# A change to a kernel

A Trainium2 kernel in Tile. Each change is traced through the code before it is run; then its result is given, and at the end why.

## The inputs

From the reference program:

~~~python
D_MODEL = 1024
BATCH = 1
SEQ = 2048
DEPTH = 1
PLE_DIM = 256
MIX_WIDTH = D_MODEL
MLA_WIDTH = MIX_WIDTH // 2
CONV_WIDTH = MIX_WIDTH - MLA_WIDTH
N_HEADS = 8
V_HEAD_DIM = MLA_WIDTH // N_HEADS
QK_NOPE_DIM = 64
QK_ROPE_DIM = 32
Q_LORA = 3 * D_MODEL // 8
KV_LORA = D_MODEL // 4
CONV_K = 3
CONV_GROUPS = 8
N_GROUPS = 4
EXPERTS_PER_GROUP = 8
N_EXPERTS = N_GROUPS * EXPERTS_PER_GROUP
TOP_K = 2
EXPERT_FF = D_MODEL // 2
ROPE_BASE = 10000.0
EPS = 1e-6
Q_BLOCK = 128
MOE_BLOCK = 128
IN_SPLITS = (Q_LORA, KV_LORA, QK_ROPE_DIM, CONV_WIDTH, CONV_WIDTH, CONV_WIDTH)
IN_COLS = sum(IN_SPLITS)
kernel_name = "hybrid_mla_shortconv_hmoe_ple"
~~~

The reference program's inputs, by name, type and shape:

~~~text
x: float32 [1, 2048, 1024]
p: float32 [1, 1, 2048, 256]
positions: int32 [1, 2048]
attn_norm_g: float32 [1, 1024]
w_in: float32 [1, 1024, 2208]
q_norm_g: float32 [1, 384]
w_uq: float32 [1, 384, 8, 96]
kv_norm_g: float32 [1, 256]
w_ukv: float32 [1, 256, 8, 128]
conv_w: float32 [1, 3, 1, 512]
w_out: float32 [1, 1024, 1024]
moe_norm_g: float32 [1, 1024]
w_group_router: float32 [1, 1024, 4]
b_group_router: float32 [1, 4]
w_expert_router: float32 [1, 1024, 32]
b_expert_router: float32 [1, 32]
w_gate: float32 [1, 32, 1024, 512]
w_up: float32 [1, 32, 1024, 512]
w_down: float32 [1, 32, 512, 1024]
ple_norm_g: float32 [1, 1024]
w_ple_gate: float32 [1, 1024, 1024]
b_ple_gate: float32 [1, 1024]
w_ple_proj: float32 [1, 256, 1024]
final_norm_g: float32 [1024]
~~~

## The kernel

This version passes the check below. Parts that the changes do not touch are left out, as marked.

~~~python
import math
from contextlib import ExitStack
import numpy as np
import concourse.bass as bass
import concourse.tile as tile
from concourse import mybir
from concourse._compat import with_exitstack
F32 = mybir.dt.float32
F32R = mybir.dt.float32r
BF = mybir.dt.bfloat16
I32 = mybir.dt.int32
AF = mybir.ActivationFunctionType
OP = mybir.AluOpType
AX = mybir.AxisListType
PSUM = bass.MemoryType.PSUM
DRAM = bass.MemoryType.DRAM
S, D = 2048, 1024
NT = S // 128
NG = 4
KD = D // 128
# ... lines 21 to 23 left out
NGR, EPG = 4, 8
E, FF = 32, 512
PD = 256
EPS = 1e-6
R1 = E * 128
R2 = R1 + E * 64
FAR = 192
NRAW, NSPLIT = 12, 10
UNITS = 8 + 2 + 12 * E + 2 + 8
NOV = 32
SKIP = 65536
LATE = 6
def row_bc(ap, n):
    return bass.AP(tensor=ap.tensor, offset=ap.offset, ap=[[0, 128], [1, n]])
class Kernel:
    def __init__(self, ctx, tc, a, out):
        self.ctx, self.tc, self.nc, self.a, self.out = ctx, tc, tc.nc, a, out
    def pool(self, st, name, bufs, **kw):
        return st.enter_context(self.tc.tile_pool(name=name, bufs=bufs, reuse_waits="tile", **kw))
    def split(self, hi, lo, src, lo_eng=None):
        nc = self.nc
        nc.scalar.activation(hi, src, AF.Copy)
        (lo_eng or nc.vector).tensor_tensor(lo, src, hi.bitcast(F32), op=OP.subtract)
    def mm3(self, ps, terms, start=True, stop=True):
        mm, n = self.nc.tensor.matmul, len(terms)
        for i, (ah, al, bh, bl) in enumerate(terms):
            mm(ps, ah, bh, start=(start and i == 0), stop=False)
            mm(ps, ah, bl, start=False, stop=False)
            mm(ps, al, bh, start=False, stop=(stop and i == n - 1))
# ... lines 53 to 74 stand in the diff
        self.cp = ctx.enter_context(tc.tile_pool(name="const", bufs=1))
        self.dram = ctx.enter_context(tc.tile_pool(name="scratch", bufs=1, space=DRAM))
        self.constants()
        d = self.dram
        self.qd = [d.tile([128, NG, 2, 512], F32, name=f"qd{p}") for p in range(H // 2)]
        self.qrd = [d.tile([4, RD, NG, 2, 512], F32, name=f"qrd{r}") for r in range(H // 4)]
        self.kd = [d.tile([128, NG, 2, 512], F32, name=f"kd{p}") for p in range(H // 2)]
        self.krd = d.tile([RD, NG, 2, 512], F32, name="krd")
        self.vd = d.tile([NT, 128, H, 2, 64], F32, name="vd")
        self.ocd = d.tile([128, 4, S], F32, name="ocd")
        self.od = [d.tile([128, S], F32, name=f"od{p}") for p in range(H // 2)]
        self.rd = d.tile([H, NG, 512], F32, name="rd")
        self.hd = d.tile([S, D], F32, name="hd")
        self.xnd = d.tile([S, D], F32, name="xnd")
        self.ppd = d.tile([S, D], F32, name="ppd")
        self.lst = d.tile([R2, 1], I32, name="lst")
        self.yd = d.tile([R2, D], F32, name="yd")
        self.lst2 = d.tile([NOV * 128, 1], I32, name="lst2")
        self.yd2 = d.tile([NOV * 128, D], F32, name="yd2")
# ... lines 94 to 97 left out
        with ExitStack() as st:
# ... lines 99 to 107 left out
            for _ in range(2):
# ... lines 109 to 111 left out
    def constants(self):
        nc, cp = self.nc, self.cp
        self.ident = cp.tile([128, 128], F32, name="ident")
        nc.gpsimd.memset(self.ident, 1.0)
        nc.gpsimd.affine_select(out=self.ident, in_=self.ident, compare_op=OP.is_equal, fill=0.0,
                                base=0, pattern=[[-1, 128]], channel_multiplier=1)
        self.identb = cp.tile([128, 128], BF, name="identb")
        nc.gpsimd.tensor_copy(self.identb, self.ident)
        self.maskb = cp.tile([128, 128], BF, name="maskb")
        nc.gpsimd.memset(self.maskb, 0.0)
        nc.gpsimd.affine_select(out=self.maskb, in_=self.maskb, compare_op=OP.is_ge, fill=-1e30,
                                base=0, pattern=[[-1, 128]], channel_multiplier=1)
        self.ones = cp.tile([128, 128], F32, name="ones")
        nc.gpsimd.memset(self.ones, 1.0)
    def project(self, st):
# ... lines 127 to 131 left out
        cp = self.pool(st, "p_const", 1)
        wk = self.pool(st, "p_wk", 2)
        lat = self.pool(st, "p_lat", 1)
        pst = self.pool(st, "p_pst", 2, space=PSUM)
        psm = self.pool(st, "p_psm", 6, space=PSUM)
        f512 = lambda name, dt=F32: wk.tile([128, 512], dt, name=name, tag="f", bufs=6)
        res = {}
        gbc = cp.tile([128, D], F32, name="gbc")
# ... lines 140 to 150 left out
        def x_norm(g):
            step = 1 if g == 0 else 4
            for t0 in range(0, 4, step):
                ss = wk.tile([128, step], F32, name="ss")
                for t in range(t0, t0 + step):
                    sq = wk.tile([128, D], BF, name="sq", tag="f", bufs=6)
# ... lines 157 to 161 left out
        def x_tiles():
            res["xh"] = xt1.tile([128, KD, 512], F32R, name="xh")
            res["xl"] = xt1.tile([128, KD, 512], F32R, name="xl")
        def x_trans(t):
            ts = slice(t * 128, t * 128 + 128)
            for kk in range(0, KD, 4):
                ps = pst.tile([128, 4, 128], F32, name="tr")
# ... lines 169 to 178 left out
        rp = cp.tile([1, 3, 128], F32, name="rp")
# ... lines 180 to 194 left out
            pc = pst.tile([128, 512], F32, name="tr")
# ... lines 196 to 235 left out
            ps = psm.tile([128, 512], F32, name="mm")
# ... lines 237 to 265 left out
            pc = pst.tile([128, 512], F32, name="tr")
# ... lines 267 to 279 left out
                rb = psm.tile([128, 512], F32, name="mm")
# ... lines 281 to 292 left out
            ps = psm.tile([128, 512], F32, name="mm")
# ... lines 294 to 300 left out
            ps = psm.tile([128, 512], F32, name="mm")
# ... lines 302 to 325 left out
            ps = psm.tile([128, 512], F32, name="mm")
# ... lines 327 to 348 left out
            ps = psm.tile([128, 512], F32, name="mm")
# ... lines 350 to 357 left out
            ps = psm.tile([128, H, 64], F32, name="mm")
# ... lines 359 to 405 left out
        for _ in range(3):
# ... lines 407 to 427 left out
    def attention(self, st):
# ... lines 429 to 435 left out
        wk = self.pool(st, "a_wk", 2)
        pss = self.pool(st, "a_pss", 5, space=PSUM)
        pst = self.pool(st, "a_pst", 2, space=PSUM)
        pso = self.pool(st, "a_pso", 1, space=PSUM)
        mm = nc.tensor.matmul
        heads, groups, exps, qs_ = {}, {}, [], {}
        def load_k(h, c):
            hd = heads.setdefault(h, dict(k={}, a0=64 if h % 2 else 0, b0=0 if h % 2 else 64))
# ... lines 444 to 456 left out
        def scores(h, g, qi, c):
            if c == 0 and qi == 0:
# ... lines 459 to 467 left out
                G = groups[h, g] = dict(pt={}, q=qs_.pop((h, g)))
# ... lines 469 to 472 left out
            G = groups[h, g]
# ... lines 474 to 495 left out
        def exp(G, qi, j, s, nm):
            nc.scalar.activation(G["P"][qi][:, j * 512:j * 512 + s.shape[1]], s, AF.Exp, bias=nm,
                                 accum_out=G["rs"][:, qi, j:j + 1])
        def transpose(h, g, jq, qi):
            G = groups[h, g]
            if qi == 0:
                G["pt"][jq] = tp.tile([128, 2, 4, 512], F32R, name="pt")
            pt = G["pt"][jq]
            n = 4 if jq < g else qi + 1
            ps = pst.tile([128, 4, 128], F32, name="tr")
            for jj in range(n):
                j = jq * 4 + jj
                nc.tensor.transpose(ps[:, jj], G["P"][qi][:, j * 128:j * 128 + 128], self.ident)
            qs = slice(qi * 128, qi * 128 + 128)
            self.split(pt[:, 0, :n, qs], pt[:, 1, :n, qs], ps[:, :n])
        def values(h, g, jq, jj):
            G = groups[h, g]
# ... lines 513 to 521 left out
        def sums(h, g):
            sm = groups[h, g]["sm"] = wk.tile([128, 4], F32, name="sm")
            nc.vector.tensor_reduce(sm, groups[h, g]["rs"][:, :, :g + 1], axis=AX.X, op=OP.add)
            nc.vector.reciprocal(sm, sm)
        def sums_row(h, g):
            G, a0 = groups[h, g], heads[h]["a0"]
            nc.gpsimd.dma_start(self.rd[h, g].rearrange("(a b) -> b a", b=128), G["sm"])
            rb = G["rb"] = wk.tile([128, 512], F32, name="rb")
            nc.gpsimd.dma_start(rb[a0:a0 + 64], self.rd[h, g].unsqueeze(0).to_broadcast([64, 512]))
        def normalise(h, g):
            G, a0, b0 = groups[h, g], heads[h]["a0"], heads[h]["b0"]
            av, A = G["av"], slice(a0, a0 + 64)
            lo = wk.tile([128, 512], F32, name="lo")
            o = wk.tile([128, 512], F32, name="o")
            nc.scalar.activation(lo[A], av[b0:b0 + 64], AF.Copy)
            nc.scalar.activation(o[A], av[A], AF.Copy)
            nc.gpsimd.tensor_tensor(o[A], o[A], lo[A], op=OP.add)
            nc.gpsimd.tensor_tensor(o[A], o[A], G["rb"][A], op=OP.mult)
            nc.gpsimd.dma_start(self.od[h // 2][A, g * 512:g * 512 + 512], o[A])
# ... lines 541 to 546 left out
        st.enter_context(tc.manual_schedule())
        nought = wk.tile([128, 256], F32, name="nought", bufs=1)
        nc.gpsimd.memset(nought, 0.0)
        def clear(r):
            nc.gpsimd.dma_start(self.yd[r:r + 512].rearrange("(p a) (b c) -> p (a b) c", p=128, c=256),
                                nought.unsqueeze(1).to_broadcast([128, 16, 256]))
# ... lines 553 to 556 left out
        for n in range(len(s_seq) + lag_v):
            if exps:
                exp(*exps.pop(0))
# ... lines 560 to 568 left out
    def ring(self, st):
        p = self.pool(st, "raws", 1, side="right")
        self.raws = [p.tile([128, D], F32, name=f"raw{i}") for i in range(NRAW)]
        p = self.pool(st, "ring", 1)
        self.units = [(p.tile([128, D], F32R, name=f"uh{i}"), p.tile([128, D], F32R, name=f"ul{i}"))
                      for i in range(NSPLIT)]
        self.rp = self.pool(st, "rt", 1)
        self.nload = self.nsplit = 0
    def load_unit(self, src):
        raw = self.raws[self.nload % NRAW]
        self.nload += 1
        self.nc.sync.dma_start(raw if len(src.shape) == 2 else raw.rearrange("p (k f) -> p k f", k=src.shape[1]), src)
    def split_unit(self, scale=None, pool=False):
        nc = self.nc
        raw = self.raws[self.nsplit % NRAW]
        uh, ul = self.units[self.nsplit % NSPLIT]
        self.nsplit += 1
        if scale is None:
            self.split(uh, ul, raw, nc.gpsimd if pool else None)
        else:
            nc.scalar.activation(uh, raw, AF.Copy, scale=scale)
            nc.vector.scalar_tensor_tensor(ul, raw, scale, uh.bitcast(F32), op0=OP.mult, op1=OP.subtract)
        return uh, ul
    def next_unit(self, pool=False):
        k = self.nsplit - 12 - 12 * E
        self.split_unit(self.gcol[:, k:k + 1] if k >= 0 else None, pool)
# ... lines 595 to 714 stand in the diff
            bc = lambda ap, shape: ap.to_broadcast([128] + shape)
            lgG = lg[:, T, :NGR]
# ... lines 717 to 786 stand in the diff
                        out=self.lst, out_offset=bass.IndirectOffsetOnAxis(ap=si[:, s, t:t + 1], axis=0),
                        in_=self.tok[:, t0 + t:t0 + t + 1], in_offset=None,
                        bounds_check=R2 - 1, oob_is_err=False)
# ... lines 790 to 836 stand in the diff
        self.cnt = rp.tile([1, E], I32, name="cnt")
        V.tensor_copy(self.cnt, run[0:1])
        nb, nbi = rp.tile([128, E], F32, name="nb"), rp.tile([128, E], I32, name="nbi")
        V.tensor_scalar(nb, run, 127.0 - FAR, 0.0, op0=OP.add, op1=OP.max)
        V.tensor_copy(nbi, nb)
        V.tensor_scalar(nbi, nbi, 7, None, op0=OP.logical_shift_right)
        V.tensor_copy(nb, nbi)
        nov = self.rt.tile([1, 1], F32, name="nov")
        V.tensor_reduce(nov, nb[0:1], axis=AX.X, op=OP.add)
        self.nov = rp.tile([1, 1], I32, name="novi")
        V.tensor_copy(self.nov, nov)
        near = rp.tile([128, 2, NT], F32, name="near")
        V.tensor_scalar(near, r12, float(FAR), None, op0=OP.is_lt)
        V.tensor_tensor(self.slot, self.slot, near, op=OP.mult)
        self.slot_i = rp.tile([128, 2, NT], I32, name="slot_i")
        V.tensor_copy(self.slot_i, self.slot)
# ... lines 853 to 862 stand in the diff
        if keep:
            self.ple[t] = keep.tile([128, 2, 128], F32, name=f"pt{t}")
            nc.scalar.activation(self.ple[t], ps, AF.Copy)
        else:
            self.ple[t] = (wk.tile([128, 2, 128], F32R, name="ph", tag="oh"),
                           wk.tile([128, 2, 128], F32R, name="pl", tag="ol"))
            self.split(*self.ple[t], ps)
    def ple_mult(self, wk, t, pss, tag="h"):
        nc = self.nc
        ph, pl = self.ple.pop(t)
        pp = wk.tile([128, D], F32, name="pp", tag=tag, bufs=3 if tag == "pp" else 2)
        for f in range(2):
            fs = slice(f * 512, f * 512 + 512)
# ... lines 876 to 884 stand in the diff
                src = (row_bc(a["b_ple_gate"], D), row_bc(a["final_norm_g"], D), self.hd[0:128],
                       self.hd[128:256])[self.nload - UNITS]
            elif i == E:
                src = a["w_ple_proj"][0, j * 128:j * 128 + 128] if j < 2 else a["w_ple_gate"][0, j * 128 - 256:j * 128 - 128]
            elif k == 0:
                src = a["w_gate"][0, i, u * 256:u * 256 + 256].rearrange("(k p) f -> p k f", p=128)
            elif k == 1:
                f, r = divmod(u, 2)
                src = a["w_up"][0, i, r * 512:r * 512 + 512, f * 256:f * 256 + 256].rearrange("(k p) f -> p k f", p=128)
            else:
                src = a["w_down"][0, i, u * 128:u * 128 + 128]
            self.load_unit(src)
    def expert_tiles(self):
        nc = self.nc
        self.est = ExitStack()
        cp = self.pool(self.est, "e_x", 1)
        self.idx = cp.tile([128, E], I32, name="idx")
        self.idx1 = cp.tile([64, E], I32, name="idx1")
        self.xT = [self.xt_pair(cp, 0)]
        self.xg = [[cp.tile([n, D], F32, name=f"xg{r}{i}") for i in range(2)] for r, n in enumerate((128, 64))]
        for r in range(2):
            for x in self.xg[r]:
                nc.scalar.activation(x.rearrange("p (a b) -> p a b", b=128),
                                     self.ones[:x.shape[0]].unsqueeze(1).to_broadcast([x.shape[0], KD, 128]),
                                     AF.Copy, scale=0.0)
    def xt_pair(self, p, i):
        return [p.tile([128, KD, 128], F32R, name=f"{n}{i}") for n in ("xh", "xl")]
    def gather(self, e, r):
        self.nc.gpsimd.indirect_dma_start(
            out=self.xg[r][e % 2], out_offset=None, in_=self.xnd,
            in_offset=bass.IndirectOffsetOnAxis(ap=(self.idx, self.idx1)[r][:, e:e + 1], axis=0),
            bounds_check=S - 1, oob_is_err=False)
    def trans(self, e, kk, pst):
        xh, xl = self.xT[e % 2]
        ps = pst.tile([128, 4, 128], F32, name="tr")
        for k in range(4):
            self.nc.tensor.transpose(ps[:, k], self.xg[0][e % 2][:, (kk + k) * 128:(kk + k) * 128 + 128], self.ident)
        self.split(xh[:, kk:kk + 4], xl[:, kk:kk + 4], ps)
    def load_counts(self):
        load = lambda ap, m, why: self.nc.values_load(ap, min_val=0, max_val=m, skip_runtime_bounds_check_because=why)
        self.counts = [load(self.cnt[:, e:e + 1], S, "a count of tokens") for e in range(E)]
        self.novv = load(self.nov[:, 0:1], NOV, "a count of blocks")
    def experts(self, st):
        tc, nc = self.tc, self.nc
        V, mm = nc.vector, nc.tensor.matmul
        self.xT.append(self.xt_pair(self.pool(self.est, "e_x1", 1), 1))
        wk = self.pool(st, "e_wk", 2)
        self.pst = self.pool(st, "e_pst", 2, space=PSUM)
        psm = self.pool(st, "e_psm", 1, space=PSUM)
        self.banks = [psm.tile([128, 512], F32, name=f"bank{i}") for i in range(6)]
        def half(ps, n, out=None):
            lo = wk.tile([64, 512], F32, name="lo", bufs=1)
            r = wk.tile([64, 256], F32, name="sum", bufs=1) if out is None else out
            nc.scalar.activation(lo[:, :n], ps[64:128, :n], AF.Copy)
            V.tensor_tensor(r[:, :n], ps[0:64, :n], lo[:, :n], op=OP.add)
            return r
        def block(e, more):
            xh, xl = self.xT[e % 2]
            pg, pg1, pu, pu1 = self.banks[0], self.banks[1], self.banks[2::2], self.banks[3::2]
            ys, y1 = self.banks[2:4], self.banks[4:6]
            unit = lambda j: self.units[(10 + 12 * e + j) % NSPLIT]
            hh = wk.tile([128, 4, 128], F32R, name="hh", bufs=1)
            hl = wk.tile([128, 4, 128], F32R, name="hl", bufs=1)
            if more:
                xs = wk.tile([128, KD, 2, 64], F32R, name="xs", bufs=1)
                hs = wk.tile([128, 4, 2, 64], F32R, name="hs", bufs=1)
            def free(pool=False):
                self.next_unit(pool)
            def prods(j, r):
                uh, ul = unit(j)
                if j < 4:
                    n, ks, nk, out = 512, (2 * j, 2 * j + 1), KD, [(pg, pg1)[r]]
                elif j < 8:
                    f, i = divmod(j - 4, 2)
                    n, ks, nk, out = 256, range(4 * i, 4 * i + 4), KD, [(pu, pu1)[r][f]]
                else:
                    n, ks, nk, out = 512, (j - 8, j - 8), 4, (ys, y1)[r]
                for i, k in enumerate(ks):
                    ps = out[i % len(out)][:, :n]
                    wh, wl = uh[:, i * n:i * n + n], ul[:, i * n:i * n + n]
                    if r:
                        s = xs[:, k] if j < 8 else hs[:, k]
                        mm(ps, s, wh, start=k == 0, stop=False)
                        mm(ps, s, wl, start=False, stop=k == nk - 1)
                    else:
                        s = (xh[:, k], xl[:, k]) if j < 8 else (hh[:, k], hl[:, k])
                        self.mm3(ps, [(*s, wh, wl)], start=k == 0, stop=k == nk - 1)
            def hidden(f, r):
                fs = slice(f * 256, f * 256 + 256)
                if r:
                    u = half(pu1[f], 256)[:, :256]
                    V.tensor_tensor(u, u, sl1[:, fs], op=OP.mult)
                else:
                    u = wk.tile([128, 256], F32, name="u", bufs=1)
# ... lines 979 to 982 left out
                ps = self.pst.tile([128, 4, 128], F32, name="tr")[:, :2, :n]
# ... lines 984 to 990 left out
            def store(r):
                y = wk.tile([128, D], F32, name="y", tag="h")
                for f in range(2):
                    fs = slice(f * 512, f * 512 + 512)
# ... lines 995 to 1003 left out
            def first(j):
                prods(j, 0)
                if j == 3:
                    nc.scalar.activation(sl, pg, AF.Silu)
                if j in (5, 7):
                    U[j] = hidden((j - 5) // 2, 0)
                if j in (6, 8):
                    hidden_trans((j - 6) // 2, 0, U[j - 1])
                if j in (8, 9) and e + 1 < E:
                    self.trans(e + 1, 4 * (j - 8), self.pst)
                if j == 11:
                    store(0)
# ... lines 1016 to 1029 left out
                ps = self.pst.tile([128, KD, 64], F32, name="tr")
# ... lines 1031 to 1057 left out
    def far_experts(self, st):
        tc, nc, a = self.tc, self.nc, self.a
        V = nc.vector
        nov = self.novv
        wk = self.pool(st, "g_wk", 1)
        pst = self.pool(st, "g_pst", 2, space=PSUM)
        psm = self.pool(st, "g_psm", 1, space=PSUM)
        banks = [psm.tile([128, 512], F32, name=f"bank{i}") for i in range(4)]
        nb, a12, r12, near = self.route_kept
# ... lines 1067 to 1079 left out
            base = wk.tile([128, E], F32, name="base")
# ... lines 1081 to 1115 left out
                    ps = pst.tile([128, 4, 128], F32, name="tr")
# ... lines 1117 to 1133 left out
                ps = pst.tile([128, 4, 128], F32, name="tr")
# ... lines 1135 to 1161 left out
        V = nc.vector
        wk = self.pool(st, "f_wk", 2)
        psm = self.pool(st, "f_psm", 5, space=PSUM)
        pst = self.pool(st, "f_pst", 3, space=PSUM)
        wg = [self.units[(12 + 12 * E + k) % NSPLIT] for k in range(KD)]
        raw = [self.raws[(UNITS + i) % NRAW] for i in range(NRAW)]
        bp, gf, hs, ys = raw[0], raw[1], raw[2:8], raw[8:12]
        st.enter_context(tc.manual_schedule())
        T = {}
        def load(t):
            d = T[t] = dict(h=hs[t % 6], y=[])
            if t > 1:
                nc.sync.dma_start(d["h"], self.hd[t * 128:t * 128 + 128])
            for s in range(2):
                y = ys[(2 * t + s) % 4]
                nc.gpsimd.indirect_dma_start(out=y, out_offset=None, in_=self.yd,
                                             in_offset=bass.IndirectOffsetOnAxis(ap=self.slot_i[:, s, t:t + 1], axis=0))
                d["y"].append(y)
# ... lines 1180 to 1183 left out
            T[t]["xn"] = wk.tile([128, D], F32, name="xn")
            nc.scalar.activation(T[t]["xn"], h, AF.Square, accum_out=ss)
        def norm(t, r):
            nc.scalar.activation(T[t]["xn"], T[t]["h"], AF.Copy, scale=r)
        def trans(t, kk):
            d = T[t]
            if kk == 0:
                d["x"] = (wk.tile([128, KD, 128], F32R, name="xh"), wk.tile([128, KD, 128], F32R, name="xl"))
            ps = pst.tile([128, 4, 128], F32, name="tr")
            for k in range(4):
                nc.tensor.transpose(ps[:, k], d["xn"][:, (kk + k) * 128:(kk + k) * 128 + 128], self.ident)
            self.split(d["x"][0][:, kk:kk + 4], d["x"][1][:, kk:kk + 4], ps)
# ... lines 1196 to 1198 left out
                d["ps"] = [psm.tile([128, 512], F32, name="mm") for _ in range(2)]
# ... lines 1200 to 1210 left out
                V.tensor_tensor(z[:, fs], d["ps"][f], bp[:, fs], op=OP.add)
# ... lines 1212 to 1219 left out
        ssum = lambda: wk.tile([128, 2], F32, name="ss", bufs=3)
# ... lines 1221 to 1223 left out
            self.ple_mult(wk, NT - LATE + j, [psm.tile([128, 512], F32, name="mm") for _ in range(2)], "pp")
        self.ple_w = [self.units[(10 + 12 * E + k) % NSPLIT] for k in range(2)]
# ... lines 1226 to 1230 left out
        ss = ssum()
# ... lines 1232 to 1238 left out
        ss = ssum()
# ... lines 1240 to 1280 left out
        d, ss = T[t], ssum()
        z, pp = wk.tile([128, D], F32, name="z", bufs=3), d["pp"]
        halves = [slice(f * 512, f * 512 + 512) for f in range(2)]
        for f, fs in enumerate(halves):
            V.tensor_tensor(z[:, fs], d["ps"][f], bp[:, fs], op=OP.add)
# ... lines 1286 to 1291 left out
        for f, fs in enumerate(halves):
# ... lines 1293 to 1301 left out
def kernel(**inputs):
# ... lines 1303 to 1306 left out
    for name in _INS:
        a = np.ascontiguousarray(inputs[name])
        arrays[f"in_{name}_dram"] = a
        args.append(nc.dram_tensor(f"in_{name}_dram", a.shape, mybir.dt.from_np(a.dtype), kind="ExternalInput").ap())
    outs = []
    for i, (shape, dtype) in enumerate(_OUTS):
        dt = mybir.dt.from_np(np.dtype(dtype))
        outs.append(nc.dram_tensor(f"out_{i}_dram", shape, dt, kind="ExternalOutput").ap())
# ... lines 1315 to 1318 left out
~~~

## The check

Each version is built for the chip and then run in the instruction-level simulator with its race detector on. The run must end, and the outputs must be finite and agree with the reference within bounds. A version can fail by a data race, a semaphore race, a deadlock, NaN or inf, wrong values, a read of memory that it has not written, or a refusal by the build. The simulator fills memory that was never written with NaN and refuses most reads of bytes that still belong to an earlier tile. Tile gives a tile its slot at its first write; tiles of one tag take their slots in the order in which the code first writes them, while other ready work may be reordered; a deadlock over slots is found when the kernel is built. The race detector takes semaphore waits and drains, with what follows from them, as order. Queue order serves between TensorE's matmuls and transposes, except in the row-tile case below; on another engine it does not order a compute instruction's write after an earlier compute instruction's read, whatever the distance. It also counts as data races, when nothing orders them, two engines on one PSUM bank and 32-partition quadrant, reads included; two matmuls from different row tiles of one tiling mode into one bank and quadrant; and two Pool instructions in which different Q7 cores both read or both write the same 16 partitions, the cores being counted from each operand's start partition. A wait on an engine's compute instruction covers its earlier compute instructions. Most reads of SBUF or PSUM bytes last written under another tensor's name are refused, padding included.

## Change 1, to the kernel above

~~~diff
--- before.py
+++ after.py
@@ -53,22 +53,25 @@
     def acc(self, ps, prods):
         for i, (l, r) in enumerate(prods):
             self.nc.tensor.matmul(ps, l, r, start=i == 0, stop=i == len(prods) - 1)
-    def rsqrt(self, pool, r, v):
+    def rsqrt(self, pool, r, v, between=lambda: None):
         nc = self.nc
         t = pool.tile([128, r.shape[1]], F32, name="rsq_t", bufs=2)
         ri = r.bitcast(I32)
         nc.vector.tensor_scalar(ri, v.bitcast(I32), 1, None, op0=OP.logical_shift_right)
         nc.vector.tensor_scalar(ri, ri, -1.0, float(0x5F3759DF), op0=OP.mult, op1=OP.add)
         for _ in range(3):
+            between()
             nc.vector.scalar_tensor_tensor(t, r, -0.5, r, op0=OP.mult, op1=OP.mult)
+            between()
             nc.vector.tensor_tensor(t, t, v, op=OP.mult)
+            between()
             nc.vector.scalar_tensor_tensor(r, t, 1.5, r, op0=OP.add, op1=OP.mult)
-    def rms(self, pool, ss, n):
+    def rms(self, pool, ss, n, between=lambda: None):
         w = ss.shape[1]
         r = pool.tile([128, w], F32, name="rms_r", bufs=3)
         v = pool.tile([128, w], F32, name="rms_v", bufs=2)
         self.nc.vector.tensor_scalar(v, ss, 1.0 / n, EPS, op0=OP.mult, op1=OP.add)
-        self.rsqrt(pool, r, v)
+        self.rsqrt(pool, r, v, between)
         return r
     def build(self):
         ctx, tc = self.ctx, self.tc
@@ -595,120 +598,116 @@
         self.unit_loads()
     def mix_out(self, st):
         tc, nc, a = self.tc, self.nc, self.a
-        mm = nc.tensor.matmul
+        mm, V = nc.tensor.matmul, nc.vector
         self.rt = self.pool(st, "m_rt", 1, side="right")
         wk = self.pool(st, "m_wk", 2, side="right")
         sx = ExitStack()
         cp = self.pool(sx, "m_const", 1)
         xk = self.pool(sx, "m_x", 1)
-        psm = self.pool(st, "m_psm", 5, space=PSUM)
-        pst = self.pool(st, "m_pst", 3, space=PSUM)
+        psm = self.pool(st, "m_psm", 4, space=PSUM)
+        pst = self.pool(st, "m_pst", 4, space=PSUM)
         rp = self.rp
+        NL = NGR + E
         kts = [4, 5, 6, 7, 0, 1, 2, 3]
-        wo = {}
-        loads = {}
-        def load(t):
+        wo, os, hs, xns, lts, self.ple = {}, {}, {}, {}, {}, {}
+        st.enter_context(tc.manual_schedule())
+        def load_o(t):
             ts = slice(t * 128, t * 128 + 128)
-            o = wk.tile([128, 8, 128], F32, name="o", bufs=1)
+            o = os[t] = wk.tile([128, 8, 128], F32, name="o", bufs=1)
             nc.sync.dma_start(o[:, 4:8], self.ocd[:, :, ts])
             for p in range(4):
                 nc.sync.dma_start(o[:, p], self.od[p][:, ts])
-            x = xk.tile([128, D], F32, name="x")
-            nc.sync.dma_start(x, a["x"][0, ts])
-            loads[t] = (o, x)
-        load(0)
+        def load_h(t):
+            hs[t] = wk.tile([128, D], F32, name="h")
+            nc.sync.dma_start(hs[t], a["x"][0, t * 128:t * 128 + 128])
+        def split_o(t, part, eng=None):
+            if part:
+                os[t] = (os[t], wk.tile([128, 8, 128], F32R, name="oh"), wk.tile([128, 8, 128], F32R, name="ol"))
+            o, oh, ol = os[t]
+            ks = slice(4 * part, 4 * part + 4)
+            self.split(oh[:, ks], ol[:, ks], o[:, ks], eng)
         for kt in kts:
             self.load_unit(a["w_out"][0, kt * 128:kt * 128 + 128])
-        for kt in kts:
-            wo[kt] = self.split_unit()
+        load_o(0)
+        load_h(0)
+        split_o(0, 1)
+        for i, kt in enumerate(kts):
+            wo[kt] = self.split_unit(pool=i in (1, 4, 7))
+            if i == 3:
+                split_o(0, 0)
         for k in range(2):
             self.load_unit(a["w_ple_proj"][0, k * 128:k * 128 + 128])
-        self.ple = {}
-        self.ple_w = [self.split_unit() for k in range(2)]
+        load_o(1)
+        load_h(1)
         gbc = cp.tile([128, D], F32, name="gbc")
         nc.sync.dma_start(gbc, row_bc(a["moe_norm_g"], D))
-        NL = NGR + E
-        rwr = wk.tile([128, KD, NL], F32, name="rwr", tag="o", bufs=1)
+        rwr = cp.tile([128, KD, NL], F32, name="rwr")
         nc.sync.dma_start(rwr[:, :, :NGR], a["w_group_router"][0].rearrange("(k p) e -> p k e", p=128))
         nc.sync.dma_start(rwr[:, :, NGR:], a["w_expert_router"][0].rearrange("(k p) e -> p k e", p=128))
         rw = cp.tile([128, KD, 2, NL], F32R, name="rw")
-        self.split(rw[:, :, 0], rw[:, :, 1], rwr)
         rb = cp.tile([128, NL], F32, name="rb")
         nc.sync.dma_start(rb[:, :NGR], row_bc(a["b_group_router"], NGR))
         nc.sync.dma_start(rb[:, NGR:], row_bc(a["b_expert_router"], E))
-        gr = wk.tile([KD, 128], F32, name="gr", tag="h")
+        gr = wk.tile([KD, 128], F32, name="gr", bufs=1)
         nc.sync.dma_start(gr, a["ple_norm_g"][0].rearrange("(k p) -> k p", p=128))
         self.gcol = rp.tile([128, KD], F32, name="gcol")
-        ps = pst.tile([128, 512], F32, name="tr")
-        nc.tensor.transpose(ps[:, :KD], gr, self.ident[:KD, :KD])
-        nc.vector.tensor_copy(self.gcol, ps[:, :KD])
         w4 = self.rt.tile([128, NGR], F32, name="w4")
         nc.gpsimd.iota(w4, pattern=[[-1, NGR]], base=NGR, channel_multiplier=0, allow_small_or_imprecise_dtypes=True)
         w8 = self.rt.tile([128, EPG], F32, name="w8")
         nc.gpsimd.iota(w8, pattern=[[-1, EPG]], base=EPG, channel_multiplier=0, allow_small_or_imprecise_dtypes=True)
         i32 = self.rt.tile([128, E], F32, name="i32")
         nc.gpsimd.iota(i32, pattern=[[1, E]], base=0, channel_multiplier=0, allow_small_or_imprecise_dtypes=True)
-        tok = self.rt.tile([128, NT], I32, name="tok")
-        nc.gpsimd.iota(tok, pattern=[[128, NT]], base=0, channel_multiplier=1)
+        self.tok = rp.tile([128, NT], I32, name="tok")
+        nc.gpsimd.iota(self.tok, pattern=[[128, NT]], base=0, channel_multiplier=1)
         tri = self.rt.tile([128, 128], BF, name="tri")
         nc.gpsimd.memset(tri, 1.0)
         nc.gpsimd.affine_select(out=tri, in_=tri, compare_op=OP.is_gt, fill=0.0, base=0,
                                 pattern=[[1, 128]], channel_multiplier=-1)
         oneb = self.rt.tile([128, 128], BF, name="oneb")
         nc.gpsimd.memset(oneb, 1.0)
-        zero = self.rt.tile([128, R2 // 128], I32, name="zero")
-        nc.gpsimd.memset(zero, SKIP)
-        nc.gpsimd.dma_start(self.lst.rearrange("(p n) o -> p (n o)", p=128), zero)
+        skip = self.rt.tile([128, R2 // 128], I32, name="skip")
+        nc.gpsimd.memset(skip, SKIP)
+        nc.gpsimd.dma_start(self.lst.rearrange("(p n) o -> p (n o)", p=128), skip)
         run = self.rt.tile([128, E], F32, name="run")
         nc.gpsimd.memset(run, 0.0)
-        self.tok = rp.tile([128, NT], I32, name="tokk")
-        nc.gpsimd.tensor_copy(self.tok, tok)
         self.w12 = rp.tile([128, 2, NT], F32, name="w12")
         e12 = rp.tile([128, 2, NT], F32, name="e12")
         r12 = rp.tile([128, 2, NT], F32, name="r12")
         a12 = rp.tile([128, 2, NT, E], BF, name="a12")
+        self.slot = rp.tile([128, 2, NT], F32, name="slot")
         lg = self.rt.tile([128, NT, NL], F32, name="lg")
-        def mix(t, between):
-            o, x = loads.pop(t)
-            oh = wk.tile([128, 8, 128], F32R, name="oh")
-            ol = wk.tile([128, 8, 128], F32R, name="ol")
-            self.split(oh[:, 4:], ol[:, 4:], o[:, 4:])
-            self.split(oh[:, :4], ol[:, :4], o[:, :4])
-            h = wk.tile([128, D], F32, name="h")
-            pss = [psm.tile([128, 512], F32, name="mm") for _ in range(2)]
-            for n, kt in enumerate(kts):
-                if n == 4:
-                    between()
-                for f in range(2):
-                    fs = slice(f * 512, f * 512 + 512)
-                    self.mm3(pss[f], [(oh[:, kt], ol[:, kt], wo[kt][0][:, fs], wo[kt][1][:, fs])],
-                             start=n == 0, stop=n == 7)
-            for f in range(2):
-                fs = slice(f * 512, f * 512 + 512)
-                nc.vector.tensor_tensor(h[:, fs], pss[f], x[:, fs], op=OP.add)
-            nc.scalar.dma_start(self.hd[t * 128:t * 128 + 128], h)
-            ss = wk.tile([128, 1], F32, name="ss")
-            nc.scalar.activation(x, h, AF.Square, accum_out=ss)
-            r = self.rms(wk, ss, D)
-            xn = xk.tile([128, D], F32, name="xn")
-            nc.vector.scalar_tensor_tensor(xn, h, r, gbc, op0=OP.mult, op1=OP.mult)
-            nc.scalar.dma_start(self.xnd[t * 128:t * 128 + 128], xn)
-            return xn
-        def route_logits(t, xn):
-            xh = xk.tile([128, KD, 128], F32R, name="xh")
-            xl = xk.tile([128, KD, 128], F32R, name="xl")
+        scat = []
+        def constants():
+            self.split(rw[:, :, 0], rw[:, :, 1], rwr)
+            ps = pst.tile([128, 512], F32, name="tr")
+            nc.tensor.transpose(ps[:, :KD], gr, self.ident[:KD, :KD])
+            V.tensor_copy(self.gcol, ps[:, :KD])
+            self.ple_w = [self.split_unit(pool=True) for k in range(2)]
+        def trans(t):
+            ts = slice(t % 2 * 128, t % 2 * 128 + 128)
+            if t % 2 == 0:
+                xns["T"] = [xk.tile([128, KD, 256], F32R, name=n) for n in ("xh", "xl")]
+            xh, xl = xns["T"]
+            xn = xns.pop(t)
             for kk in range(0, KD, 4):
                 ps = pst.tile([128, 4, 128], F32, name="tr")
                 for k in range(4):
                     nc.tensor.transpose(ps[:, k], xn[:, (kk + k) * 128:(kk + k) * 128 + 128], self.ident)
-                self.split(xh[:, kk:kk + 4], xl[:, kk:kk + 4], ps)
-            ps = pst.tile([128, 2, NL], F32, name="tr")
-            for k in range(KD):
-                mm(ps, xh[:, k], rw[:, k], start=k == 0, stop=False)
-                mm(ps, xl[:, k], rw[:, k], start=False, stop=k == KD - 1)
-            nc.vector.tensor_tensor(lg[:, t], ps[:, 0], rb, op=OP.add)
-            nc.vector.tensor_tensor(lg[:, t], ps[:, 1], lg[:, t], op=OP.add)
-        V = nc.vector
+                self.split(xh[:, kk:kk + 4, ts], xl[:, kk:kk + 4, ts], ps)
+            nc.scalar.dma_start(self.xnd[t * 128:t * 128 + 128], xn)
+        def logits(t):
+            xh, xl = xns["T"]
+            ps = pst.tile([128, 512], F32, name="tr")[:2 * NL, :256]
+            self.acc(ps, [(rw[:, k], x[:, k]) for k in range(KD) for x in (xh, xl)])
+            lts[t] = wk.tile([2 * NL, 256], F32, name="lt", bufs=1)
+            nc.scalar.activation(lts[t], ps, AF.Copy)
+        def logits_back(t):
+            lt = lts.pop(t)
+            ps = pst.tile([128, 2, 2, NL], F32, name="tr")
+            for i in range(2):
+                nc.tensor.transpose(ps[:, i], lt[:, i * 128:i * 128 + 128], self.ident[:2 * NL, :2 * NL])
+            V.tensor_tensor(lg[:, t:t + 2], ps[:, :, 0], rb.unsqueeze(1).to_broadcast([128, 2, NL]), op=OP.add)
+            V.tensor_tensor(lg[:, t:t + 2], ps[:, :, 1], lg[:, t:t + 2], op=OP.add)
         def route(t0, n):
             T = slice(t0, t0 + n)
             sm = lambda name, shape, dt=F32, tag=None: self.rt.tile([128] + shape, dt, name="r_" + name, tag="r_" + (tag or name))
@@ -717,70 +716,66 @@
             lgE = lg[:, T, NGR:].rearrange("p t (g e) -> p t g e", g=NGR)
             m = sm("m", [n])
             d4 = sm("d4", [n, NGR])
-            V.tensor_reduce(m, lgG, axis=AX.X, op=OP.max)
-            V.tensor_tensor(d4, lgG, bc(m.unsqueeze(2), [n, NGR]), op=OP.subtract)
+            yield V.tensor_reduce(m, lgG, axis=AX.X, op=OP.max)
+            yield V.tensor_tensor(d4, lgG, bc(m.unsqueeze(2), [n, NGR]), op=OP.subtract)
             ge = sm("ge", [n, NGR])
             nc.scalar.activation(ge, d4, AF.Exp)
             gp = sm("gp", [n])
-            V.tensor_reduce(gp, ge, axis=AX.X, op=OP.add)
-            V.reciprocal(gp, gp)
             def first(hot, d, w, k):
                 km = sm("km", [n])
                 key = sm(f"key{k}", [n, k])
-                V.tensor_scalar(key, d, 0.0, None, op0=OP.is_equal)
-                V.tensor_tensor(key, key, bc(w.unsqueeze(1), [n, k]), op=OP.mult)
-                V.tensor_reduce(km, key, axis=AX.X, op=OP.max)
-                V.tensor_tensor(hot, key, bc(km.unsqueeze(2), [n, k]), op=OP.is_equal)
+                yield V.tensor_scalar(key, d, 0.0, None, op0=OP.is_equal)
+                yield V.tensor_tensor(key, key, bc(w.unsqueeze(1), [n, k]), op=OP.mult)
+                yield V.tensor_reduce(km, key, axis=AX.X, op=OP.max)
+                yield V.tensor_tensor(hot, key, bc(km.unsqueeze(2), [n, k]), op=OP.is_equal)
             og = sm("og", [n, NGR])
-            first(og, d4, w4, NGR)
+            yield from first(og, d4, w4, NGR)
             pr = sm("pr", [n, NGR, EPG])
-            V.tensor_tensor(pr, lgE, bc(og.unsqueeze(3), [n, NGR, EPG]), op=OP.mult)
+            yield V.tensor_tensor(pr, lgE, bc(og.unsqueeze(3), [n, NGR, EPG]), op=OP.mult)
             s8 = sm("s8", [n, EPG])
-            V.tensor_reduce(s8, pr.rearrange("p t g e -> p t e g"), axis=AX.X, op=OP.add)
-            V.tensor_reduce(m, s8, axis=AX.X, op=OP.max)
-            V.tensor_tensor(s8, s8, bc(m.unsqueeze(2), [n, EPG]), op=OP.subtract)
+            yield V.tensor_reduce(s8, pr.rearrange("p t g e -> p t e g"), axis=AX.X, op=OP.add)
+            yield V.tensor_reduce(m, s8, axis=AX.X, op=OP.max)
+            yield V.tensor_tensor(s8, s8, bc(m.unsqueeze(2), [n, EPG]), op=OP.subtract)
             o1 = sm("o1", [n, EPG])
             o2 = sm("o2", [n, EPG])
-            first(o1, s8, w8, EPG)
-            V.scalar_tensor_tensor(s8, o1, -3e38, s8, op0=OP.mult, op1=OP.add)
+            yield from first(o1, s8, w8, EPG)
+            yield V.scalar_tensor_tensor(s8, o1, -3e38, s8, op0=OP.mult, op1=OP.add)
             m2 = sm("m2", [n])
-            V.tensor_reduce(m2, s8, axis=AX.X, op=OP.max)
-            V.tensor_tensor(s8, s8, bc(m2.unsqueeze(2), [n, EPG]), op=OP.subtract)
-            first(o2, s8, w8, EPG)
+            yield V.tensor_reduce(m2, s8, axis=AX.X, op=OP.max)
+            yield V.tensor_tensor(s8, s8, bc(m2.unsqueeze(2), [n, EPG]), op=OP.subtract)
+            yield from first(o2, s8, w8, EPG)
             ex = sm("ex", [n])
             nc.scalar.activation(ex, m2, AF.Exp)
-            den = sm("den", [n])
-            V.tensor_scalar(den, ex, 1.0, None, op0=OP.add)
-            V.reciprocal(den, den)
-            V.tensor_tensor(self.w12[:, 0, T], gp, den, op=OP.mult)
-            V.tensor_tensor(self.w12[:, 1, T], self.w12[:, 0, T], ex, op=OP.mult)
             A = sm("A", [2, n, NGR, EPG])
             for s, o in enumerate((o1, o2)):
                 for t in range(n):
-                    V.tensor_tensor(A[:, s, t], bc(og[:, t].unsqueeze(2), [NGR, EPG]), bc(o[:, t].unsqueeze(1), [NGR, EPG]),
-                                    op=OP.mult)
+                    yield V.tensor_tensor(A[:, s, t], bc(og[:, t].unsqueeze(2), [NGR, EPG]),
+                                          bc(o[:, t].unsqueeze(1), [NGR, EPG]), op=OP.mult)
             A = A.rearrange("p s t g e -> p s t (g e)")
-            nc.gpsimd.tensor_copy(a12[:, :, T], A)
             ab = sm("ab", [n, E], BF)
-            V.tensor_tensor(ab, A[:, 0], A[:, 1], op=OP.add)
+            yield V.tensor_tensor(ab, A[:, 0], A[:, 1], op=OP.add)
+            yield "ranks"
             pr_ = pst.tile([128, n, E], F32, name="tr")
             mm(pr_, tri, ab, start=True, stop=True)
             pt_ = pst.tile([128, n, E], F32, name="tr")
             mm(pt_, oneb, ab, start=True, stop=True)
+            den = sm("den", [n])
+            yield V.tensor_reduce(gp, ge, axis=AX.X, op=OP.add)
+            yield V.tensor_scalar(den, ex, 1.0, None, op0=OP.add)
+            q = sm("q", [2, n, E])
+            for s in range(2):
+                yield V.tensor_tensor(q[:, s], A[:, s], bc(i32.unsqueeze(1), [n, E]), op=OP.mult)
+            yield V.tensor_reduce(e12[:, :, T], q, axis=AX.X, op=OP.add)
             rk = sm("rk", [n, E], tag="pr")
             for t in range(n):
-                V.tensor_tensor(rk[:, t], pr_[:, t], run, op=OP.add)
-                V.tensor_tensor(run, pt_[:, t], run, op=OP.add)
-            q = sm("q", [2, n, E])
+                yield V.tensor_tensor(rk[:, t], pr_[:, t], run, op=OP.add)
+                yield V.tensor_tensor(run, pt_[:, t], run, op=OP.add)
             for s in range(2):
-                V.tensor_tensor(q[:, s], A[:, s], rk, op=OP.mult)
-            V.tensor_reduce(r12[:, :, T], q, axis=AX.X, op=OP.add)
-            for s in range(2):
-                V.tensor_tensor(q[:, s], A[:, s], bc(i32.unsqueeze(1), [n, E]), op=OP.mult)
-            V.tensor_reduce(e12[:, :, T], q, axis=AX.X, op=OP.add)
+                yield V.tensor_tensor(q[:, s], A[:, s], rk, op=OP.mult)
+            yield V.tensor_reduce(r12[:, :, T], q, axis=AX.X, op=OP.add)
             e_, r_ = e12[:, :, T], r12[:, :, T]
             si = sm("si", [2, n], I32)
-            V.scalar_tensor_tensor(si, r_, float(E), e_, op0=OP.mult, op1=OP.add)
+            yield V.scalar_tensor_tensor(si, r_, float(E), e_, op0=OP.mult, op1=OP.add)
             for t in range(n):
                 for s in range(2):
                     d = nc.gpsimd.indirect_dma_start(
@@ -790,47 +785,132 @@
                     for o in scat:
                         tc.declare_no_dep(d.ins, o.ins, reason="other tokens' places")
                     scat.append(d)
+            nc.gpsimd.tensor_copy(a12[:, :, T], A)
+            yield "listed"
+            yield V.reciprocal(gp, gp)
+            yield V.reciprocal(den, den)
+            yield V.tensor_tensor(self.w12[:, 0, T], gp, den, op=OP.mult)
+            yield V.tensor_tensor(self.w12[:, 1, T], self.w12[:, 0, T], ex, op=OP.mult)
             u0, u1 = sm("u0", [2, n]), sm("u1", [2, n])
-            V.scalar_tensor_tensor(u0, e_, 128.0, r_, op0=OP.mult, op1=OP.add)
-            V.tensor_scalar(u1, e_, -64.0, float(R1 - 128), op0=OP.mult, op1=OP.add)
+            yield V.scalar_tensor_tensor(u0, e_, 128.0, r_, op0=OP.mult, op1=OP.add)
+            yield V.tensor_scalar(u1, e_, -64.0, float(R1 - 128), op0=OP.mult, op1=OP.add)
             q2 = sm("q2", [2, n])
-            V.tensor_scalar(q2, r_, 128.0, None, op0=OP.is_ge)
-            V.tensor_tensor(u1, u1, q2, op=OP.mult)
-            V.tensor_tensor(self.slot[:, :, T], u0, u1, op=OP.add)
-        self.slot = rp.tile([128, 2, NT], F32, name="slot")
-        scat, xns = [], {}
-        def between(t):
-            if t:
-                route_logits(t - 1, xns.pop(t - 1))
-            if t in (4, 8, 12):
-                route(t - 4, 4)
-            if t == NT - 1:
-                route(t - 3, 3)
-            if 1 <= t <= LATE:
-                self.ple_prep(wk, NT - LATE - 1 + t, pst, rp)
+            yield V.tensor_scalar(q2, r_, 128.0, None, op0=OP.is_ge)
+            yield V.tensor_tensor(u1, u1, q2, op=OP.mult)
+            yield V.tensor_tensor(self.slot[:, :, T], u0, u1, op=OP.add)
+        todo = []
+        def go(k=-1, ranks=False):
+            while todo and k:
+                if todo[0][1] and not ranks:
+                    return
+                todo[0][1], ranks = False, False
+                s = next(todo[0][0], todo)
+                if s is todo:
+                    todo.pop(0)
+                elif isinstance(s, str):
+                    todo[0][1] = s == "ranks"
+                    if s == "listed":
+                        return
+                k -= 1
+        def mix(t, ns):
+            _, oh, ol = os[t][:3]
+            if 0 in ns:
+                os[t] += ([psm.tile([128, 512], F32, name="mm") for _ in range(2)],)
+            for n in ns:
+                for f in range(2):
+                    fs = slice(f * 512, f * 512 + 512)
+                    self.mm3(os[t][3][f], [(oh[:, kts[n]], ol[:, kts[n]], wo[kts[n]][0][:, fs], wo[kts[n]][1][:, fs])],
+                             start=n == 0, stop=n == 7)
+        def residual(t):
+            h, pss = hs[t], os.pop(t)[3]
+            for f in range(2):
+                fs = slice(f * 512, f * 512 + 512)
+                V.tensor_tensor(h[:, fs], pss[f], h[:, fs], op=OP.add)
+            ss = wk.tile([128, 1], F32, name="ss")
+            nc.scalar.activation(wk.tile([128, D], BF, name="sq", bufs=1), h, AF.Square, accum_out=ss)
+            nc.scalar.dma_start(self.hd[t * 128:t * 128 + 128], h)
+            return ss
+        def norm(t, ss):
+            r = self.rms(wk, ss, D, lambda: go(1))
+            xns[t] = xk.tile([128, D], F32, name="xn")
+            V.scalar_tensor_tensor(xns[t], hs.pop(t), r, gbc, op0=OP.mult, op1=OP.mult)
+        late = list(range(NT - LATE, NT))
         for t in range(NT):
             if t + 1 < NT:
-                load(t + 1)
-            xns[t] = mix(t, lambda: between(t))
-        banks = lambda: [psm.tile([128, 512], F32, name="mm") for _ in range(2)]
-        for t in range(2):
-            self.ple_prep(wk, t, pst)
-            self.ple_mult(wk, t, banks())
-        route_logits(NT - 1, xns[NT - 1])
+                for part in (1, 0):
+                    split_o(t + 1, part, nc.gpsimd)
+            if t + 2 < NT:
+                load_o(t + 2)
+            if 1 <= t <= LATE:
+                self.ple_load(wk, late[t - 1])
+            if t >= NT - 2:
+                self.ple_load(wk, t - NT + 2)
+            mix(t, range(0, 2))
+            if t and t % 2 and t > 2:
+                logits_back(t - 3)
+                if t in (5, 9, 13):
+                    todo.append([route(t - 5, 4), False])
+                if t == NT - 1:
+                    todo.append([route(t - 3, 2), False])
+                    go()
+            mix(t, range(2, 4))
+            if t == 1:
+                constants()
+            if 2 <= t <= LATE + 1:
+                self.ple_prep(wk, late[t - 2], pst, rp)
+            if t == NT - 1:
+                self.ple_prep(wk, 0, pst)
+            mix(t, range(4, 6))
+            if t:
+                trans(t - 1)
+            go(20)
+            mix(t, range(6, 8))
+            go(3, True)
+            ss = residual(t)
+            if t + 2 < NT:
+                load_h(t + 2)
+            if t >= 2:
+                self.unit_loads(1)
+            if t and t % 2 == 0:
+                logits(t - 2)
+            norm(t, ss)
+        def fill(t, prep=True):
+            if prep and t + 1 < NT - LATE:
+                self.ple_prep(wk, t + 1, pst)
+            if t + 2 < NT - LATE:
+                self.ple_load(wk, t + 2)
+            self.ple_mult(wk, t, [psm.tile([128, 512], F32, name="mm") for _ in range(2)])
+        self.split_unit(pool=True)
+        self.split_unit(pool=True)
+        go()
+        fill(0)
+        go()
+        self.split_unit(pool=True)
+        fill(1)
+        trans(NT - 1)
+        fill(2)
+        logits(NT - 2)
+        self.ple_prep(wk, 4, pst)
+        logits_back(NT - 2)
         sx.close()
         self.expert_tiles()
-        route(NT - 1, 1)
+        todo.append([route(NT - 2, 2), False])
+        go()
+        self.split_unit(pool=True)
+        fill(3, False)
+        fill(4)
+        go(-1, True)
         nc.sync.dma_start(self.idx, self.lst[0:R1].rearrange("(p e) o -> p (e o)", e=E))
         nc.sync.dma_start(self.idx1, self.lst[R1:R2].rearrange("(p e) o -> p (e o)", e=E))
         for e in range(2):
             self.gather(e, 0)
         self.gather(0, 1)
-        self.unit_loads()
-        for t in range(2, NT - LATE):
-            self.ple_prep(wk, t, pst)
-            self.ple_mult(wk, t, banks())
-            self.split_unit()
-            self.unit_loads()
+        go()
+        for t in range(5, NT - LATE):
+            fill(t)
+            if t < 9:
+                self.split_unit()
+            self.unit_loads(3)
         assert self.nsplit == 18
         for k in range(2):
             self.trans(0, 4 * k, pst)
@@ -853,10 +933,11 @@
         self.wn = rp.tile([128, 2, NT], F32, name="wn")
         V.tensor_tensor(self.wn, self.w12, near, op=OP.mult)
         self.route_kept = (nb, a12, r12, near)
+    def ple_load(self, wk, t):
+        self.ple[t] = wk.tile([128, PD], F32, name="p")
+        self.nc.sync.dma_start(self.ple[t], self.a["p"][0, 0, t * 128:t * 128 + 128])
     def ple_prep(self, wk, t, pst, keep=None):
-        nc = self.nc
-        pt = wk.tile([128, PD], F32, name="p")
-        nc.sync.dma_start(pt, self.a["p"][0, 0, t * 128:t * 128 + 128])
+        nc, pt = self.nc, self.ple[t]
         ps = pst.tile([128, 2, 128], F32, name="tr")
         for k in range(2):
             nc.tensor.transpose(ps[:, k], pt[:, k * 128:k * 128 + 128], self.ident)
@@ -876,9 +957,10 @@
             self.mm3(pss[f], [(ph[:, k], pl[:, k], self.ple_w[k][0][:, fs], self.ple_w[k][1][:, fs]) for k in range(2)])
             nc.scalar.activation(pp[:, fs], pss[f], AF.Copy)
         nc.scalar.dma_start(self.ppd[t * 128:t * 128 + 128], pp)
-    def unit_loads(self):
+    def unit_loads(self, most=NRAW):
         a = self.a
-        while self.nload < min(self.nsplit + NRAW, UNITS + 4):
+        stop = min(self.nload + most, self.nsplit + NRAW, UNITS + 4)
+        while self.nload < stop:
             i, j = divmod(self.nload - 10, 12)
             k, u = divmod(j, 4)
             if self.nload >= UNITS:
~~~

### Trace

1. The diff, in order.
- `rsqrt`/`rms`: gain a `between` hook, called 9 times per `rms` (3 rounds of 3).
- `mix_out` setup: PSUM pools become 4 + 4 banks, and `manual_schedule` is entered. `o`, `h` and `oh/ol` loads are split out. `rwr` moves to `m_const`, `gr` gets its own tag, and `tok` is written straight into `rp`.
- `trans`/`logits`/`logits_back`: pairs of token tiles, with `xh/xl` [128,8,256] and `lt` bufs=1.
- `route`: becomes a generator with string yields `"ranks"` and `"listed"`. The batch size at the end changes to 2.
- `go`, `mix`, `residual`, `norm`, the main loop and `fill`: new driver code. The old direct `route` calls are removed.
- `ple_load` is split from `ple_prep`, and `unit_loads` takes `most`.

2. PSUM count. `m_psm` 4 and `m_pst` 4 make 8 banks, the Trainium skill's limit. `mix(t)` takes two `mm` tiles and `residual(t)` frees them; `fill` takes two. A `[128,4,128]` F32 tile is 2048 bytes, one bank. `logits` writes [72,256], 1024 bytes; `logits_back` writes 2*2*36*4 = 576 bytes. All fit.

3. Are `xh/xl` (bufs 1) overwritten early? At t=1 `trans(0)` fills half 0, at t=2 `trans(1)` fills half 1, then `logits(0)` reads both. `trans(2)` at t=3 takes new tiles after that. `xn`, one buffer, is written by `norm(t)` after `trans(t-1)`. `lt` is written at even t and read at t+1. Order follows the tile dependencies, so this closes.

4. `oh/ol` with `ph/pl`: `ple_prep(0)` at t=15 takes the slot of `oh14`, whose last reader `mix(14)` is earlier. `ple_prep(1)` comes in `fill(0)` after `mix(15)`. Each later `ple_prep(t+2)` in `fill(t+1)` follows `ple_mult(t)`. `p` holds two: loads of `late[t-1]` precede the prep of `late[t-2]`, and `late[t-3]` was read one trip before. Closed.

5. `h` has two slots. At t=0 `load_h(2)` is coded before `norm(0)`, which still reads `hs[0]`. Can that lock? The load sits on the sync queue and `norm(0)` on Vector; `norm(0)` needs `ss`, `gbc` and `xn`, all from earlier sync entries. Nothing that `norm(0)` awaits is behind the load in the queue. With order kept per engine there is no cycle; how strictly `manual_schedule` orders between engines is not printed.

6. Unit count: 8 in setup, 2 in `constants` make 10; the tail adds 2 + 1 + 1 = 14, and t=5..8 add 4, so 18, matching `assert self.nsplit == 18`.

7. Now the generator, since all of `r12`, `e12`, `slot`, `w12`, `run` come from it. Steps before `"ranks"` for n=4: 2 + `first` 4 + `pr` 1 + 3 = 10; `first` 14; `scalar_tensor_tensor`, max, subtract 17; `first` 21; `A` 8 gives 29; `ab` 30; `"ranks"` is 31. For n=2, `A` is 4 and `"ranks"` is 27. After it: `gp`, `den`, two `q`, `e12`, then 2n rank steps, two `q`, `r12`, `si`, then `"listed"`. Then nine more: two reciprocals, two `w12`, `u0`, `u1`, `q2`, `u1`, `slot`.

8. Batch route(0,4), appended at t=5. `go(20)` makes 20, `go(3, True)` 23, `norm` 9 hooks: the eighth meets `"ranks"`, the ninth returns. At t=6 `go(20)` returns at once on `if todo[0][1] and not ranks`. `go(3, True)` and the hooks give 12 steps. At t=7 `go(20)` runs `run3`, `q`, `q`, `r12`, `si`, `"listed"` and returns; the following `go(3, True)` and hooks finish nine and pop. `pt_` stays live over t=7's `trans`, one of 4 slots; taken from a free pool the others remain. This batch and the one at t=9 close.

9. Batch route(8,4), appended at t=13, reaches `"ranks"` at t=13 and 12 steps further at t=14. At t=15 comes `todo.append([route(t - 3, 2), False])` and `go()`. Does that `go()` reach the new batch? No: the front entry is still route(8,4); it runs to `"listed"`, and `if s == "listed": return` leaves.

10. Rest of t=15. `go(20)`: nine steps of batch 8, one for the pop (`k -= 1` is reached), ten of route(12,2). `go(3, True)`: the flag is False, so `ranks` is spent on an ordinary step; 13 done. `norm`: 22 done. `"ranks"` is number 27 and has not been met.

11. The tail. First `go()`: steps 23 to 27, flag set True, the next turn returns. `fill(0)`, then second `go()`: flag True, `ranks` False, returns with nothing done. After `logits_back(14)`, `todo.append([route(NT - 2, 2), False])` puts route(14,2) behind; `go()` again returns at once. `go(-1, True)` passes the stop of route(12,2) and returns at its `"listed"`. The `idx` loads and gathers are then issued with no scatter yet of tokens 1792 to 2047.

12. Last `go()`: nine steps of route(12,2), pop, then route(14,2) up to its `"ranks"`, where the loop returns. Is there a later call? The `range(5, NT - LATE)` loop holds `fill`, `split_unit` and `unit_loads` only, and the lines down to `cnt` and `near` hold none. So route(14,2) never gets past `"ranks"`.

13. Consequence. `r12[:, :, 14:16]`, `e12`, `w12`, `slot` and `a12` at those tiles are written only after `"ranks"`; no memset covers them. `V.tensor_scalar(near, r12, float(FAR), ...)` reads all 16 columns, four of them [2 rows x 2 tiles] unwritten. `V.tensor_tensor(self.slot, self.slot, near, ...)` does likewise. `rp` is the `ring` pool's memory, possibly used earlier by other tiles. `run` also lacks 256 tokens' counts, so values would be wrong later.

14. Weighing. The unfinished batch is certain on every schedule, and its first sign is Vector's read of `r12` bytes that nobody wrote. NaN spreading on or wrong values would come behind it; the `h` slot order in step 5 is only possible. The forecast is a refused read of unwritten memory.

Verdict before the run: it reads memory that it has not written, or goes out of bounds (chance of passing: 7 in 100).

### Result

The version read memory that it had not written, or went out of bounds.

~~~text
RuntimeError: Attempt to read data for sbuf tensor r12_10297 (id: 1128) accessed memory that's potentially conflicting with
  - pt_10087 (line 505, id: 1069)
~~~

## Trying a fix

Steps 11 and 12 found this: `route(14, 2)` halts at `"ranks"`, so `r12_10297` columns 14 and 15 still hold the bytes of `pt_10087`. The `go()` after `fill(0)` must release `route(12, 2)`, leaving the later `go(-1, True)` for the last batch.

~~~diff
--- before.py
+++ after.py
@@ -885,5 +885,5 @@
         go()
         fill(0)
-        go()
+        go(-1, True)
         self.split_unit(pool=True)
         fill(1)
~~~

After `fill(0)` the patched call runs `route(12, 2)` to `"listed"`. The next `go()` finishes it and brings `route(14, 2)` to `"ranks"`; `go(-1, True)` lists it before the `idx` loads, and the last `go()` writes `slot`. The two rank tiles are read within the same call, so four `tr` slots suffice, and the splits still total 18. A fault later in the run, hidden until now, is the remaining risk; a pass is likely. Chance of passing: 87 in 100.

The patched version passed the check.

The patched version passes: the refused read is gone and no second fault showed behind it. By the code the patch cures the fault, since `route(14, 2)` is now exhausted before `near` reads `r12`. It was not run on a chip. No part of the change is undone; the rank steps and scatters of `route(12, 2)` now precede `fill(1)`. A `go(-1, True)` right after `fill(1)` would also serve by the code, untried.

## Why change 1 failed

The rule that decides is the check's: most reads of bytes that still belong to an earlier tile are refused, and Vector's read of `r12` for `near` is one of them. In the kernel before the change `near` read all of `r12` as well, but `route` was a plain call that ran to its end, so every column had been written.

By the code a chip would be harmed: 256 tokens are never scattered or counted, and `slot` stays unwritten for them yet indexes the gather from `self.yd`.

The trace in hindsight. Steps 11 and 12 decided it, and the recount of steps 7 and 10 agrees: `"ranks"` at 31 for n=4 and 27 for n=2, 22 steps of `route(12, 2)` by the end of t=15.

Step 13, "reads all 16 columns": `r12` is [128, 2, 16], so 32 columns per partition, four of them unwritten.

Step 4, "Each later `ple_prep(t+2)` in `fill(t+1)`": `ple_prep(4)` is called outright before `fill(3, False)`. It still follows `ple_mult(2)`, so the closing holds.

Step 8 counted on a free `tr` slot beside `pt_`, and step 5 left `manual_schedule` open; the patched version built and ran to its end, so neither locked. Step 5's "all from earlier sync entries" holds for `gbc` alone: `ss` is the sum of the `Square` on `nc.scalar`, and `xn` is what `norm` itself writes.

Step 13's "possibly used earlier by other tiles" is borne out by the message, but its "the `ring` pool's memory" misnames the pool: `self.rp` is the pool `"rt"`, opened in `ring` after the pool `"ring"` that holds the units.

To carry over. When straight-line code becomes generators driven by a queue with stop marks, find for the mark of every queued item a call that passes it after the mark is met, since a leave to pass that comes earlier is spent on an ordinary step, and check that every item has run past the writes of a result before that result is read.
